# A change to a kernel

A Trainium2 kernel in Tile. Each change is traced through the code before it is run; then its result is given, and at the end why.

## The inputs

From the reference program:

~~~python
D_MODEL = 1024
BATCH = 1
SEQ = 256
DEPTH = 2
N_MIXERS = 2
N_HEADS = 16
HEAD_DIM = D_MODEL // N_HEADS
MOBA_BLOCK = 256
MOBA_TOPK = 3
Q_CHUNK = 32
ROPE_THETA = 10000.0
CONV_WIDTH = 3
D_FF = 2816
RMS_EPS = 1e-6
NEG_INF = -1e30
N_CONV_LAYERS = (DEPTH + 1) // 2
N_ATTN_LAYERS = DEPTH // 2
kernel_name = "hybrid_shortconv_moba_convffn"
_drawn_inputs = setup_inputs
def setup_inputs(seed: int = 0) -> dict:
    key = jax.random.key(seed)
    ks = jax.random.split(key, 16)
    D = D_MODEL
    f32 = jnp.float32
    def nrm(k, shape, scale):
        return jax.random.normal(k, shape, dtype=f32) * scale
    return {
        "x": nrm(ks[0], (BATCH, SEQ, D), 1.0),
        "mix_norm": 1.0 + nrm(ks[1], (DEPTH, D), 0.02),
        "sc_w_in": nrm(ks[2], (N_CONV_LAYERS, D, 3 * D), D ** -0.5),
        "sc_w_conv": nrm(ks[3], (N_CONV_LAYERS, CONV_WIDTH, D), CONV_WIDTH ** -0.5),
        "sc_w_out": nrm(ks[4], (N_CONV_LAYERS, D, D), D ** -0.5),
        "moba_w_qkv": nrm(ks[5], (N_ATTN_LAYERS, D, 3 * D), D ** -0.5),
        "moba_w_o": nrm(ks[6], (N_ATTN_LAYERS, D, D), D ** -0.5),
        "ffn_norm": 1.0 + nrm(ks[7], (DEPTH, D), 0.02),
        "ffn_w_up": nrm(ks[8], (DEPTH, D, 2 * D_FF), D ** -0.5),
        "ffn_w_conv": nrm(ks[9], (DEPTH, CONV_WIDTH, 2 * D_FF), CONV_WIDTH ** -0.5),
        "ffn_w_down": nrm(ks[10], (DEPTH, D_FF, D), D_FF ** -0.5),
        "final_norm": 1.0 + nrm(ks[11], (D,), 0.02),
    }
def setup_inputs(seed=0):
    import zlib
    import numpy as np
    out = dict(_drawn_inputs(seed))
    spreads = {}
    factors = {'ffn_norm': 3.469, 'final_norm': 2.827}
    for name, (base, spread) in spreads.items():
        noise = np.random.default_rng([zlib.crc32(name.encode()), seed]).standard_normal(out[name].shape)
        drawn = base * np.exp(spread * noise) if base else spread * noise
        out[name] = __import__('jax').numpy.asarray(drawn.astype(out[name].dtype))
    for name, factor in factors.items():
        out[name] = (out[name] * factor).astype(out[name].dtype)
    return out
~~~

## The kernel

This version passes the check below.

~~~python
from contextlib import ExitStack
from functools import partial
import numpy as np
import concourse.bass as bass
import concourse.tile as tile
from concourse import mybir
from concourse._compat import with_exitstack
F32 = mybir.dt.float32
F32R = mybir.dt.float32r
AF = mybir.ActivationFunctionType
ALU = mybir.AluOpType
P = 128
D = 1024
T = 256
DFF = 2816
NH = 16
HD = 64
ND = D // P
NF = DFF // P
EPS = 1e-6
NEG = -1e30
U = 1024
LAG_MIX = 3
LAG_FFN = 4
NG = 4
GROUPS = 4
LOADS = 4
SPLITS = 6
NBIG = 14
NT = 10
LINE = 128
INPUTS_AT = {0: 0, "out": 0, 1: 0, "down0": 0, 2: 0, "o": 0, 3: 0, "down1": 0}
NPS = 7
def in_turn(w):
    return w.reshape(*w.shape[:-1], -1, 2).swapaxes(-1, -2).reshape(w.shape)
WARM = 7
FIRST = [(0, ((0, 0),)), (0, ((0, 1), (0, 2)))]
FIRST += [(k, tuple((j, i) for i in range(3))) for k, j in ((0, 1), (1, 0), (1, 1))]
FIRST += [(k, tuple((j, i) for j in range(2) for i in range(3))) for k in range(2, ND)]
def weight_plan():
    plan = [("first", n) for n in range(len(FIRST))]
    for j in range(ND):
        if j > 1:
            plan += [("in", 0, 1, j), ("in", 0, 2, j), ("in", 0, 0, j)]
        if j >= LAG_MIX:
            plan.append(("out", 0, j - LAG_MIX))
    plan += [("out", 0, j) for j in range(ND - LAG_MIX, ND)]
    for layer in range(2):
        if layer == 1:
            for g in range(GROUPS):
                plan += [(n, g, half) for n in "qk" for half in range(2)]
                if g in (0, GROUPS - 1):
                    plan += [("v", g // 2, c) for c in range(4)]
            plan += [("o", m) for m in range(ND)]
        for j in range(NF):
            plan += [("up", layer, 0, j), ("up", layer, 1, j)]
            if j >= LAG_FFN:
                plan.append(("down", layer, j - LAG_FFN))
        plan += [("down", layer, j) for j in range(NF - LAG_FFN, NF)]
    return plan
PLAN = weight_plan()
INDEX = {k: i for i, k in enumerate(PLAN)}
NU = len(PLAN)
def weights_at(u, part):
    n = PLAN[u]
    if n[0] == "v" or n[:2] == ("down", 1):
        return 64
    if n[0] == "up" and n[1] == 1 and n[3] > LAG_FFN:
        return 16 if part == "lo" else 48
    second = {"first": n[1] % 2, "in": n[2:3] == (2,), "out": True, "down": False, "up": n[2:3] == (1,)}
    return 16 if second.get(n[0], n[-1] % 2) else 48
WIDTH = [P * len(FIRST[k[1]][1]) if k[0] == "first" else U for k in PLAN]
CHUNKS = [[0, 1, 2, 3, 4], [5, 6], [7, 8], [9, 10]]
while CHUNKS[-1][-1] + 1 < NU:
    _s = CHUNKS[-1][-1] + 1
    CHUNKS.append(list(range(_s, min(_s + 2, NU))))
CHUNK_OF = {u: (c, sum(WIDTH[v] for v in us if v < u)) for c, us in enumerate(CHUNKS) for u in us}
CHUNK_WIDTH = [sum(WIDTH[u] for u in us) for us in CHUNKS]
CHUNK_START = [P * sum(CHUNK_WIDTH[:c]) for c in range(len(CHUNKS))]
class InOrder:
    def __init__(self, tc, engine):
        self.tc, self.engine, self.last = tc, engine, None
    def __getattr__(self, name):
        f = getattr(self.engine, name)
        def call(*args, **kw):
            r = f(*args, **kw)
            if self.last is not None:
                self.tc.add_manual_dep(
                    r.ins,
                    self.last.name,
                    mybir.DependencyInfo(
                        mybir.DependencyClass.NoSync, mybir.DependencyReason.DATA
                    ),
                    reason="issue order",
                )
            self.last = r.ins
            return r
        return call
@with_exitstack
def trunk(ctx: ExitStack, tc: tile.TileContext, x, wall, small, ropes, masks, final, out):
    nc = tc.nc
    V, S, G, E, Q = (
        InOrder(tc, e) for e in (nc.vector, nc.scalar, nc.gpsimd, nc.tensor, nc.sync)
    )
    cp = ctx.enter_context(tc.tile_pool(name="cp", bufs=1))
    wp = ctx.enter_context(tc.tile_pool(name="wp", bufs=LOADS))
    ap_ = ctx.enter_context(tc.tile_pool(name="act", bufs=2))
    pp = ctx.enter_context(tc.tile_pool(name="pp", bufs=4, space=bass.MemoryType.PSUM))
    head = cp.tile([P, NG * ND + 2 * T], F32, name="head")
    gn_c = head[:, : NG * ND]
    xt = [head[:, NG * ND :].rearrange("p (a t) -> p a t", a=2)]
    xt += [cp.tile([P, 2, T], F32, name=f"xt{i}") for i in range(1, 4)]
    sm = cp.tile([P, 3 * ND + 2 * 3 * 2 * NF], F32, name="sm")
    rope = cp.tile([P, 3, T], F32, name="rope")
    mk = cp.tile([P, P + T], F32, name="mk")
    ones = cp.tile([P, P], F32, name="ones")
    eps = cp.tile([P, 80], F32, name="eps")[:, 0:1]
    ones_r = cp.tile([P, P + 80], F32R, name="ones_r")[:, :P]
    def line(pool, w, off=0, dtype=F32, **kw):
        return pool.tile([P, -(-(off + w) // LINE) * LINE], dtype, **kw)[:, off : off + w]
    class Turned:
        def __init__(self, places):
            self.columns = places.rearrange("p a i -> p i a")
            self.places = places
    def by_place(v):
        return v.rearrange("p (i a) -> p a i", a=2)
    def turned(**kw):
        return Turned(ap_.tile([P, T], F32R, **kw).rearrange("p (a i) -> p a i", a=2))
    def gain(i, m):
        return gn_c[:, i * ND + m : i * ND + m + 1]
    def mix_tap(t, j):
        o = t * ND + j
        return sm[:, o : o + 1]
    def ffn_tap(layer, t, half, j):
        o = 3 * ND + ((layer * 3 + t) * 2 + half) * NF + j
        return sm[:, o : o + 1]
    state = {"dma": 0, "split": 0}
    raw, hi, lo = {}, {}, {}
    def load_chunk(queue=None):
        c = state["dma"]
        state["dma"] += 1
        w = CHUNK_WIDTH[c]
        raw[c] = wp.tile([P, w], F32, name=f"raw{c}", tag="raw", bufs=LOADS)
        if queue is None:
            load_part(Q, c, 0, w)
    def load_part(queue, c, a, b):
        s = CHUNK_START[c]
        src = wall[s : s + P * CHUNK_WIDTH[c]].rearrange("(p f) -> p f", p=P)
        queue.dma_start(raw[c][:, a:b], src[:, a:b])
    def load_unit(queue, u):
        c, o = CHUNK_OF[u]
        load_part(queue, c, o, o + WIDTH[u])
    def load_x(queue, *ks):
        o = NG * ND
        a, b = o + ks[0] * T if ks[0] else 0, o + (ks[-1] + 1) * T
        if ks[-1] < 2:
            dst = head[:, a:b]
        else:
            dst = xt[ks[0] // 2][:, ks[0] % 2 : ks[-1] % 2 + 1, :].rearrange("p a t -> p (a t)")
        queue.dma_start(dst, x[:, a:b])
    def split_next(later=False):
        u = state["split"]
        if u >= NU:
            return
        state["split"] += 1
        c, o = CHUNK_OF[u]
        while state["dma"] <= min(c + LOADS - 1, len(CHUNKS) - 1):
            load_chunk()
        w = WIDTH[u]
        src = raw[c][:, o : o + w]
        at = {n: weights_at(u, n) for n in ("hi", "lo")}
        hi[u], lo[u] = (
            line(wp, U + 127 - at[n], at[n], F32R, name=f"{n}{u}", tag=n, bufs=SPLITS)[:, :w]
            for n in ("hi", "lo")
        )
        if u < 2:
            V.tensor_copy(hi[u], src)
            V.tensor_sub(lo[u], src, hi[u].bitcast(F32))
            if u == 0:
                scaled(0, (0,), nm0)
            return
        S.activation(hi[u], src, AF.Copy)
        low = partial(V.tensor_sub, lo[u], src, hi[u].bitcast(F32))
        if later:
            return low
        low()
    def unit(key):
        u = INDEX[key]
        while state["split"] <= u:
            split_next()
        return hi[u], lo[u]
    tasks = []
    def spawn(*gens):
        tasks.extend(gens)
    def slot(splits=1, ahead=True):
        for _ in range(splits if ahead else 0):
            split_next()
        def place(g):
            return g.__name__ != "gathered", (g.__name__ == "rotate") == ahead
        for g in sorted(tasks, key=place):
            if next(g, StopIteration) is StopIteration:
                tasks.remove(g)
        for _ in range(0 if ahead else splits):
            split_next()
    def bank(name, tag="b"):
        return pp.tile([P, 2, T], F32, name=name, tag=tag, bufs=4)
    class Norm:
        def __init__(self):
            self.xh, self.xl, self.sq, self.total = [None] * ND, [None] * ND, [], None
            self.plain, self.both = [None] * ND, [None] * ND
    def xslice(m):
        return xt[m // 2][:, m % 2, :]
    def square(i, pair, nm):
        nm.sq.append(pair_tile(f"sq{i}_{pair}"))
        S.activation(nm.sq[-1], xt[pair], AF.Square)
    def sum_squares(i, nm, early=False):
        if early:
            a = nm.sq[0]
            for pair in range(1, 4):
                V.tensor_add(a, a, nm.sq[pair])
                yield
        else:
            a, b, c, d = nm.sq
            V.tensor_add(a, a, b)
            V.tensor_add(c, c, d)
            yield
            V.tensor_add(a, a, c)
        total = half_tile(f"total{i}")
        V.tensor_add(total, a[:, 0, :], a[:, 1, :])
        nm.total = [
            ap_.tile([P, T], F32R, name=f"total{c}{i}", tag=f"total{c}", bufs=1) for c in "hl"
        ]
        V.tensor_copy(nm.total[0], total)
        V.tensor_sub(nm.total[1], total, nm.total[0].bitcast(F32))
    def scaled(i, ms, nm):
        for m in ms:
            tile_ = ap_.tile([P, 2 * T], F32R, name=f"x{i}_{m}", tag=f"x{m}", bufs=1)
            if i == 2:
                x_ = xslice(m).rearrange("p (a i) -> p a i", a=2)
                parts = tile_.rearrange("p (c a i) -> p c a i", c=2, a=2)
                nm.plain[m] = tuple(tile_[:, c * T : (c + 1) * T] for c in range(2))
            else:
                x_ = by_place(xslice(m))
                parts = tile_.rearrange("p (a c i) -> p c a i", c=2, a=2)
                nm.both[m] = tile_.rearrange("p (a i) -> p i a", a=2)
            xh, xl = (Turned(parts[:, c]) for c in range(2))
            h, l = xh.places, xl.places
            S.activation(h, x_, AF.Copy, scale=gain(i, m))
            V.scalar_tensor_tensor(
                l, x_, gain(i, m), h.bitcast(F32), op0=ALU.mult, op1=ALU.subtract
            )
            nm.xh[m], nm.xl[m] = xh.columns, xl.columns
    def prep(i, pair, nm, splits=2):
        scaled(i, (2 * pair, 2 * pair + 1), nm)
        if pair:
            square(i, pair - 1, nm)
        if pair == 3:
            square(i, pair, nm)
            sums = sum_squares(i, nm)
            next(sums)
            for _ in range(splits):
                split_next()
            next(sums, None)
    def table(func):
        t = line(ap_, 1, name="table", tag="table", bufs=1)
        S.activation(t, ones[:, 0:1], func)
    def finish_norm(i, nm, squared=False, tag="b"):
        ps = bank(f"ss{i}", tag=tag)
        for part, total in enumerate(nm.total):
            E.matmul(
                ps[:, 0, :], ones_r, total, start=part == 0, stop=part == 1, skip_group_check=True
            )
        rms = line(ap_, T, name=f"rms{i}", tag="rms", bufs=1)
        S.activation(rms, ps[:, 0, :], AF.Sqrt, bias=eps, scale=1.0 / D)
        nm.r = line(ap_, T, name=f"rstd{i}", tag="rstd", bufs=2)
        V.reciprocal(nm.r, rms)
        if squared:
            nm.r2 = ap_.tile([P, T], F32, name=f"rstd2{i}", tag="rstd2", bufs=1)
            V.tensor_mul(nm.r2, nm.r, nm.r)
    def by_token(nm):
        nm.rc = line(ap_, 2, name="rc", tag="rc", bufs=1)
        diagonal = half_tile("diagonal")
        for t in range(2):
            V.tensor_tensor_reduce(
                diagonal[:, :P], nm.r[:, t * P : (t + 1) * P], ident,
                op0=ALU.mult, op1=ALU.add, scale=1.0, scalar=0.0, accum_out=nm.rc[:, t : t + 1],
            )
    def passes(dst, w, a, start, stop):
        wh, wl = w
        ah, al = a
        kw = {"skip_group_check": True}
        E.matmul(dst, wh, ah, start=start, stop=False, **kw)
        E.matmul(dst, wh, al, start=False, stop=False, **kw)
        E.matmul(dst, wl, ah, start=False, stop=stop, **kw)
    def project(dst, w, nm, ks=range(ND), start=True):
        wh, wl = w
        for k in ks:
            s = slice(k * P, (k + 1) * P)
            passes(
                dst, (wh[:, s], wl[:, s]), (nm.xh[k], nm.xl[k]), start=start and k == 0, stop=k == ND - 1
            )
    def project_both(dst, w, nm, ks=range(ND)):
        wh, wl = w
        kw = {"skip_group_check": True}
        for k in ks:
            s = slice(k * P, (k + 1) * P)
            E.matmul(
                dst.rearrange("p c t -> p (c t)"), wh[:, s], nm.both[k], start=k == 0, stop=False, **kw
            )
            E.matmul(dst[:, 0, :], wl[:, s], nm.xh[k], start=False, stop=k == ND - 1, **kw)
    class Accum:
        def __init__(self, name):
            self.b = [bank(f"{name}{i}", tag="a") for i in range(4)]
        def add(self, key, a, first, last, ms=range(ND)):
            wh, wl = unit(key)
            for m in ms:
                s = slice(m * P, (m + 1) * P)
                passes(
                    self.b[m // 2][:, m % 2, :],
                    (wh[:, s], wl[:, s]),
                    a,
                    start=first and m % 2 == 0,
                    stop=last,
                )
        def finish(self, keys, parts, then):
            for pair in range(4):
                for m in (2 * pair, 2 * pair + 1):
                    for n, (key, a) in enumerate(zip(keys, parts)):
                        self.add(key, a, False, n == len(keys) - 1, [m])
                V.tensor_add(xt[pair], xt[pair], self.b[pair])
                if pair:
                    then(pair - 1)
            then(3)
    class TokenAccum:
        def __init__(self, name):
            self.b = [
                [bank(f"{name}{t}{h}").rearrange("p a t -> p (a t)") for h in range(2)]
                for t in range(2)
            ]
        def seed(self, t, h, x):
            S.activation(self.b[t][h], x, AF.Copy)
        def add(self, key, a, first, last, ts=range(2), cols=((0, 512), (512, D))):
            wh, wl = (w.rearrange("p (h a i) -> p h i a", h=2, a=2) for w in unit(key))
            kw = {"skip_group_check": True}
            for t in ts:
                ah, al = (v[:, t * P : (t + 1) * P] for v in a)
                for c0, c1 in cols:
                    s = (slice(None), c0 // 512, slice(c0 % 512 // 2, (c0 % 512 + c1 - c0) // 2))
                    if c0 == self.CUT:
                        dst = self.end
                    else:
                        dst = self.b[t][c0 // 512][:, c0 % 512 : c0 % 512 + c1 - c0]
                    E.matmul(dst, ah, wh[s], start=False, stop=False, **kw)
                    E.matmul(dst, al, wh[s], start=False, stop=False, **kw)
                    E.matmul(dst, ah, wl[s], start=False, stop=last, **kw)
        CUT = 768
        def finish(self, keys, parts, then):
            self.end = bank("end", tag="a")[:, 0, :]
            S.activation(self.end, self.b[1][1][:, self.CUT - 512 :], AF.Copy)
            both, last = ((0, 512), (512, D)), len(keys) - 1
            norm = self.norm(0, self.b[0], (0, 512, D))
            for n, (key, a) in enumerate(zip(keys, parts)):
                for cols in both:
                    self.add(key, a, False, n == last, [0], [cols])
                    if n == last:
                        next(norm)
            cuts = (0, 512, self.CUT, D)
            b = (self.b[1][0], self.b[1][1][:, : self.CUT - 512], self.end)
            norm = self.norm(1, b, cuts)
            for cols in zip(cuts, cuts[1:]):
                for n, (key, a) in enumerate(zip(keys, parts)):
                    self.add(key, a, False, n == last, [1], [cols])
                next(norm)
        def norm(self, t, b, cuts):
            ss, rms, r = (
                ap_.tile([P, 4], F32, name=f"{n}4_{t}", tag=f"{n}4", bufs=2)
                for n in ("ss", "rms", "r")
            )
            of = [pair_tile(f"of{t}{h}").rearrange("p a t -> p (a t)") for h in range(2)]
            of = [of[c // 512][:, c % 512 : c % 512 + e - c] for c, e in zip(cuts, cuts[1:])]
            gains = [gain_row[:, c:e] for c, e in zip(cuts, cuts[1:])]
            sq = pair_tile(f"sq4_{t}").rearrange("p a t -> p (a t)")
            last = len(b) - 1
            for n, v in enumerate(b):
                square = sq[:, : cuts[n + 1] - cuts[n]]
                S.activation(square, v, AF.Square, scale=D**-0.5, accum_out=ss[:, n : n + 1])
                if n == last:
                    break
                V.tensor_mul(of[n], v, gains[n])
                so_far = ss[:, n : n + 1]
                V.tensor_scalar(
                    ss[:, 3:4], so_far, EPS if n == 0 else ss[:, 3:4], None, op0=ALU.add
                )
                yield
            S.activation(rms[:, 0:1], ss[:, last : last + 1], AF.Sqrt, bias=ss[:, 3:4])
            V.reciprocal(r[:, 0:1], rms[:, 0:1])
            rows = out[t * P : (t + 1) * P]
            S.activation(of[0], of[0], AF.Copy, scale=r[:, 0:1])
            V.scalar_tensor_tensor(
                of[last], b[last], r[:, 0:1], gains[last], op0=ALU.mult, op1=ALU.mult
            )
            (S if t else Q).dma_start(rows[:, 0:512], of[0])
            Q.dma_start(rows[:, cuts[last] : D], of[last])
            if last == 2:
                V.tensor_scalar(of[1], of[1], r[:, 0:1], None, op0=ALU.mult)
                Q.dma_start(rows[:, cuts[1] : cuts[2]], of[1])
            yield
    def split_act(h, l, v):
        S.activation(h, v, AF.Copy)
        V.tensor_sub(l, v, h.bitcast(F32))
    def half_tile(name):
        return ap_.tile([P, T], F32, name=name, tag="t", bufs=NT)
    def pair_tile(name):
        return ap_.tile([P, 2, T], F32, name=name, tag="big", bufs=NBIG)
    def split_turned(name, v):
        h, l = (turned(name=name + c, tag="ps" + c, bufs=NPS) for c in "hl")
        split_act(h.places, l.places, by_place(v))
        return h.columns, l.columns
    def split_tiles(name, kind):
        return tuple(
            line(ap_, T, INPUTS_AT[kind], F32R, name=name + c, tag="ps" + c, bufs=NPS) for c in "hl"
        )
    def taps(*parts):
        for y, src, w in parts:
            S.activation(y, src, AF.Copy, scale=w(2))
        for t in (1, 0):
            o = 2 - t
            for y, src, w in parts:
                V.scalar_tensor_tensor(
                    y[:, o:], src[:, : T - o], w(t), y[:, o:], op0=ALU.mult, op1=ALU.add
                )
    V.memset(ones, 1.0)
    V.memset(eps, EPS)
    V.tensor_copy(ones_r, ones)
    for _ in range(4):
        load_chunk("by unit")
    load_unit(Q, 0)
    load_x(S, 0)
    load_unit(S, 1)
    load_unit(Q, 2)
    load_x(Q, 1)
    load_unit(Q, 3)
    load_unit(Q, 4)
    load_x(Q, 2)
    load_unit(Q, 5)
    load_x(Q, 3)
    load_unit(Q, 6)
    load_x(Q, 4, 5)
    load_unit(Q, 7)
    load_unit(Q, 8)
    load_x(Q, 6, 7)
    load_unit(Q, 9)
    load_unit(Q, 10)
    Q.dma_start(sm, small)
    ident = mk[:, 0:P]
    causal1 = mk[:, P : P + T]
    causal0 = causal1[:, P:T]
    table(AF.Sqrt)
    nm0 = nm = Norm()
    busy = bank("busy", tag="a")
    for _ in range(WARM):
        E.matmul(busy[:, 0, :P], ones, ones, start=True, stop=True)
    ys = {}
    def mix_cv(j, cv_ps, out_y):
        cn, cv, y = (half_tile(f"{n}{j}") for n in ("cn", "cv", "y"))
        V.tensor_mul(cn, cv_ps[:, 0, :], nm0.r2)
        V.tensor_mul(cv, cv_ps[:, 1, :], cn)
        yield
        taps((y, cv, lambda t: mix_tap(t, j)))
        G.tensor_mul(y, y, nm0.r)
        out_y.append(y)
    def mix_b(j, b_ps, in_y, wait=1):
        for _ in range(wait):
            yield
        yb = half_tile(f"yb{j}")
        V.tensor_mul(yb, b_ps[:, 0, :], in_y[0])
        yield
        ys[j] = split_turned(f"ys{j}", yb)
    firsts = [(bank(f"cv{j}", tag="a"), bank(f"b{j}", tag="a")) for j in range(2)]
    sums = sum_squares(0, nm, True)
    for n, (k, cols) in enumerate(FIRST):
        if k and cols[0] == (0, 0):
            scaled(0, (k,), nm)
            unit(("first", n))
            if k % 2 == 0:
                square(0, k // 2 - 1, nm)
            if k in (5, 7):
                next(sums)
        wh, wl = unit(("first", n))
        three = [(wh, nm.xh[k]), (wh, nm.xl[k]), (wl, nm.xh[k])]
        for w, x_ in three if n else three[::2] + three[1:2]:
            for c, (j, i) in enumerate(cols):
                E.matmul(
                    firsts[j][i // 2][:, i % 2, :],
                    w[:, c * P : (c + 1) * P],
                    x_,
                    start=k == 0 and w is wh and x_ is nm.xh[k] and i != 1,
                    stop=k == 7 and w is wl,
                    skip_group_check=True,
                )
    square(0, 3, nm)
    for _ in sums:
        pass
    for _ in range(3):
        split_next()
    finish_norm(0, nm, squared=True)
    for j, (cv_ps, b_ps) in enumerate(firsts):
        box = []
        spawn(mix_cv(j, cv_ps, box), mix_b(j, b_ps, box, 2 + j))
    for j in range(2, ND):
        cv_ps, b_ps, box = bank(f"cv{j}"), bank(f"b{j}"), []
        project(cv_ps[:, 0, :], unit(("in", 0, 1, j)), nm)
        slot(1 + (j in (4, 7)))
        project(cv_ps[:, 1, :], unit(("in", 0, 2, j)), nm, start=False)
        spawn(mix_cv(j, cv_ps, box))
        slot()
        project(b_ps[:, 0, :], unit(("in", 0, 0, j)), nm)
        spawn(mix_b(j, b_ps, box))
        slot()
        if j >= LAG_MIX:
            if j == LAG_MIX:
                acc = Accum("mo")
            acc.add(("out", 0, j - LAG_MIX), ys[j - LAG_MIX], j == LAG_MIX, False)
            slot()
    for j in range(ND - LAG_MIX, ND - 2):
        acc.add(("out", 0, j), ys[j], False, False)
        slot()
    while tasks:
        slot(0)
    nm = Norm()
    acc.finish(
        [("out", 0, j) for j in (ND - 2, ND - 1)],
        [ys[j] for j in (ND - 2, ND - 1)],
        lambda pair: prep(1, pair, nm),
    )
    def ffn(layer, nm, i, then):
        acc, ps = (TokenAccum if then is None else Accum)(f"fo{layer}"), {}
        gus = {}
        tag = "ab"[then is not None]
        gns = {}
        def gathered(j, h):
            S.activation(gns[j][:, h, :], gus[j][h][:, 1, :], AF.Copy)
            V.tensor_add(gns[j][:, h, :], gus[j][h][:, 0, :], gns[j][:, h, :])
            yield
        def whole(j):
            gn, y = gns.pop(j), pair_tile(f"gy{layer}_{j}")
            s, p = half_tile(f"s{layer}_{j}"), half_tile(f"p{layer}_{j}")
            V.tensor_mul(gn, gn, nm.r[:, None, :].to_broadcast([P, 2, T]))
            yield
            taps(*((y[:, h, :], gn[:, h, :], partial(ffn_tap, layer, half=h, j=j)) for h in range(2)))
            yield
            S.activation(s, y[:, 0, :], AF.Silu)
            V.tensor_mul(p, s, y[:, 1, :])
            yield
            if layer == 0:
                ps[j] = split_turned(f"ps{layer}_{j}", p)
                return
            ps[j] = split_tiles(f"ps{layer}_{j}", f"down{layer}")
            split_act(*ps[j], p)
        for j in range(NF):
            if layer == 0 and j == 2:
                Q.dma_start(rope, ropes)
                Q.dma_start(mk, masks)
            gu = gus[j] = [bank(f"gu{layer}_{j}_{h}", tag=tag) for h in range(2)]
            gns[j] = pair_tile(f"gn{layer}_{j}")
            wg, wu = unit(("up", layer, 0, j)), unit(("up", layer, 1, j))
            if j == 0:
                for ks in ((0, 1), (2, 3), (4, 5), (6, 7)):
                    project_both(gu[0], wg, nm, ks)
                    project_both(gu[1], wu, nm, ks)
                spawn(gathered(0, 0), gathered(0, 1))
                if then is None:
                    spawn(turn(acc))
                slot()
                slot()
            else:
                project_both(gu[0], wg, nm)
                spawn(gathered(j, 0))
                slot()
                project_both(gu[1], wu, nm)
                spawn(gathered(j, 1))
                if j == 1:
                    finish_norm(i, nm, tag=tag)
                    table(AF.Silu)
                    spawn(whole(0))
                spawn(whole(j))
                slot()
            if j >= LAG_FFN:
                acc.add(("down", layer, j - LAG_FFN), ps[j - LAG_FFN], j == LAG_FFN, False)
                slot()
        last = range(NF - 2 - (then is None), NF)
        for j in range(NF - LAG_FFN, last[0]):
            acc.add(("down", layer, j), ps[j], False, False)
            slot()
        while tasks:
            slot(0)
        table(AF.Sqrt)
        acc.finish([("down", layer, j) for j in last], [ps[j] for j in last], then)
    nm2 = Norm()
    ffn(0, nm, 1, lambda pair: prep(2, pair, nm2))
    nm = nm2
    vts = cp.tile([P, 2, NH, HD], F32, name="vts")
    vt = [vts[:, t] for t in range(2)]
    ohl = line(ap_, 4 * ND * T // 2, INPUTS_AT["o"], F32R, name="ohl", tag="ohl", bufs=1)
    ohl = ohl.rearrange("p (c g a t) -> p c g a t", c=2, a=2, t=T)
    qkr, probs, pts, os_, held = {}, {}, {}, {}, []
    def rotate(n, g, i, ps):
        a, b = pair_tile(f"{n}a{g}"), pair_tile(f"{n}b{g}")
        def product(dst, half, turns):
            V.tensor_mul(
                dst.rearrange("p c (a i) -> p c a i", a=2),
                by_place(ps[half][:, i, :])[:, None].to_broadcast([P, 2, 2, T // 2]),
                turns.rearrange("p c (a i) -> p c a i", a=2),
            )
        product(a, 0, rope[:, 1:3, :])
        yield
        product(b, 1, rope[:, 0:2, :])
        V.tensor_add(a, a, b)
        qkr[n, g] = a
    def group(g):
        ps = [bank(f"qk{g}_0"), None]
        for i, n in enumerate("qk"):
            if g == 0 and i == 0:
                ps[1] = bank(f"qk{g}_1")
                units = [unit((n, g, half)) for half in range(2)]
                for ks in ((0, 1), (2, 3), (4, 5), (6, 7)):
                    for half in range(2):
                        project(ps[half][:, 0, :], units[half], nm, ks)
            for half in range(2):
                if ps[half] is None:
                    ps[half] = bank(f"qk{g}_{half}")
                if g or i:
                    project(ps[half][:, i, :], unit((n, g, half)), nm, start=i == 0)
                if half == 0:
                    (held.append if g == 0 else spawn)(rotate(n, g, i, ps))
                slot(ahead=g < 2)
                yield
    def v_stage(half):
        vps = [bank(f"v{half}_{t}").rearrange("p a t -> p (a t)") for t in range(2)]
        for c in range(4):
            wh, wl = (
                w.rearrange("p (k a i) -> p k i a", k=2, a=2) for w in unit(("v", half, c))
            )
            for k2 in range(2):
                k = 2 * c + k2
                s = (slice(None), k2)
                for t in range(2):
                    ts_ = slice(t * P, (t + 1) * P)
                    xh, xl = (x_[:, ts_] for x_ in nm.plain[k])
                    kw = {"skip_group_check": True}
                    E.matmul(vps[t], xh, wh[s], start=k == 0, stop=False, **kw)
                    E.matmul(vps[t], xl, wh[s], start=False, stop=False, **kw)
                    E.matmul(vps[t], xh, wl[s], start=False, stop=k == 7, **kw)
            if c == 3:
                spawn(evac_v(half, vps))
            slot(ahead=half == 0)
            yield
    def evac_v(half, vps):
        for t in range(2):
            S.activation(
                vt[t][:, half * 8 : half * 8 + 8, :],
                vps[t].rearrange("p (h d) -> p h d", d=HD),
                AF.Copy,
                scale=nm.rc[:, t : t + 1],
            )
        yield
    SPANS = ((0, T, 1), (T, T + P, 0))
    def scores(g):
        q, k = qkr.pop(("q", g)), qkr.pop(("k", g))
        ps = [bank(f"s{g}_{h}", tag="a").rearrange("p a t -> p (a t)") for h in range(4)]
        for half in range(2):
            for c0, c1, t in SPANS:
                for h in range(4):
                    rows = slice(32 * h, 32 * h + 32)
                    E.matmul(
                        ps[h][:, c0:c1],
                        q[rows, half, t * P : (t + 1) * P],
                        k[rows, half, : c1 - c0],
                        start=half == 0 and t == 1,
                        stop=half == 1,
                        skip_group_check=True,
                    )
        spawn(softmax(g, ps))
        if g:
            next(tasks[-1])
    def softmax(g, ps):
        sm = [pair_tile(f"sm{g}_{h}").rearrange("p a t -> p (a t)") for h in range(4)]
        mx, nmx, sums, inv = (
            line(ap_, 8, name=f"{n}{g}", tag=n) for n in ("mx", "nmx", "sums", "inv")
        )
        parts = [(2 * h + t, h, slice(c0, c1)) for h in range(4) for c0, c1, t in SPANS]
        for c, h, cols in parts:
            V.tensor_tensor_reduce(
                sm[h][:, cols], ps[h][:, cols], causal1 if c % 2 else causal0,
                op0=ALU.add, op1=ALU.max, scale=1.0, scalar=NEG, accum_out=mx[:, c : c + 1],
            )
            if c % 4 == 2:
                two = slice(2 * h - 2, 2 * h + 2)
                V.tensor_scalar(nmx[:, two], mx[:, two], -(HD**-0.5), None, op0=ALU.mult)
        if g == 0:
            yield
        for c, h, cols in parts:
            v = sm[h][:, cols]
            S.activation(
                v, v, AF.Exp, bias=nmx[:, c : c + 1], scale=HD**-0.5, accum_out=sums[:, c : c + 1]
            )
        yield
        V.reciprocal(inv, sums)
        for c, h, cols in parts:
            v = sm[h][:, cols]
            V.tensor_scalar(v, v, inv[:, c : c + 1], None, op0=ALU.mult)
        probs[g] = sm
    def transpose(g):
        sm = probs.pop(g)
        pts[g] = []
        for h in range(4):
            pt = bank(f"pt{g}_{h}", tag="a").rearrange("p a t -> p (a t)")
            E.transpose(pt[:, 0:P], sm[h][:, T : T + P], ident)
            E.transpose(pt[:, P:T], sm[h][:, 0:P], ident)
            E.transpose(pt[:, T : T + P], sm[h][:, P:T], ident)
            sb = pair_tile(f"ptsb{g}_{h}").rearrange("p a t -> p (a t)")[:, : T + P]
            S.activation(sb, pt[:, : T + P], AF.Copy)
            pts[g].append(sb)
    def values(g, now=False):
        pt = pts.pop(g)
        o = bank(f"o{g}")
        for e in range(2):
            for t in range(2):
                for h in (2 * e, 2 * e + 1):
                    E.matmul(
                        o[h % 2 * HD : (h % 2 + 1) * HD, e, t * P : T],
                        vt[t][:, 4 * g + h, :],
                        pt[h][:, T * t : T * t + (T if t == 0 else P)],
                        start=e == 0 and t == 0,
                        stop=t == 1,
                        skip_group_check=True,
                    )
        hl = [ohl[:, c, g].rearrange("p e (a i) -> p e a i", a=2) for c in range(2)]
        for e in range(2):
            os_[2 * g + e] = tuple(v[:, e].rearrange("p a i -> p i a") for v in hl)
        def split_values():
            split_act(*hl, o.rearrange("p e (i a) -> p e a i", a=2))
            yield
        spawn(split_values())
        if now:
            next(tasks[-1])
    def stage(*gens):
        for g in gens:
            yield from g
    steps = stage(group(0), v_stage(0))
    for n, _ in enumerate(steps):
        if n == 2:
            finish_norm(2, nm)
            V.tensor_mul(rope, rope, nm.r[:, None, :].to_broadcast([P, 3, T]))
            spawn(*held)
            table(AF.Exp)
        if n == 5:
            by_token(nm)
        if n == 7:
            scores(0)
    for g in range(1, GROUPS):
        last = g == GROUPS - 1
        steps = stage(group(g), *([v_stage(1)] if last else []))
        for n, _ in enumerate(steps):
            if n == 0 and g > 1:
                scores(g - 1)
                values(g - 2)
            if n == 3:
                transpose(g - 1)
            if n == 4:
                scores(g)
    transpose(GROUPS - 1)
    ao = [bank(f"ao{pair}") for pair in range(2)]
    def part(m, ks):
        ps = ao[m // 2]
        wh, wl = unit(("o", m))
        for k in ks:
            s = slice(k * P, (k + 1) * P)
            passes(
                ps[:, m % 2, :],
                (wh[:, s], wl[:, s]),
                os_[k],
                start=m % 2 == 0 and k == 0,
                stop=k == ND - 1,
            )
    early = range(ND // 2)
    part(0, early)
    part(1, early)
    split_next()
    values(GROUPS - 2, True)
    values(GROUPS - 1, True)
    table(AF.Sqrt)
    part(2, early)
    ao += [bank(f"ao{pair}", tag="a") for pair in range(2, 4)]
    blocks = vts.rearrange("p t n d -> p (t n d)").rearrange("p (j m a) -> p j m a", m=ND, a=32)
    rest = {}
    def turn_pair(pair):
        V.transpose(
            blocks[:, :, 2 * pair : 2 * pair + 2, :].rearrange("p j m a -> p m j a"),
            xt[pair].rearrange("p m (j a) -> p m j a", a=32),
        )
    def turn(acc):
        turn_pair(3)
        yield
        rows = blocks.rearrange("p (t q) m a -> p t q (m a)", t=2)
        moved = rest["moved"]
        for i in range(4):
            for q in range(4):
                Q.dma_start(
                    moved[32 * q : 32 * q + 32, :, i * T : (i + 1) * T], rows[32 * i : 32 * i + 32, :, q]
                )
            if i % 2:
                yield
        for _ in range(3):
            yield
        for t in range(2):
            for h in range(2):
                acc.seed(t, h, moved[:, t, h * 2 * T : (h + 1) * 2 * T])
            yield
    nm = Norm()
    for pair in range(4):
        for m in (2 * pair, 2 * pair + 1):
            part(m, range(ND // 2 if m < 3 else 0, ND))
            if m % 2 == 0:
                low = split_next(later=True)
        V.tensor_add(xt[pair], xt[pair], ao[pair])
        low()
        scaled(3, (2 * pair, 2 * pair + 1), nm)
        slot()
        if pair:
            square(3, pair - 1, nm)
            turn_pair(pair - 1)
    square(3, 3, nm)
    for _ in sum_squares(3, nm):
        pass
    late = line(ap_, 4 * ND * T // 2, 0, F32, name="late", tag="ohl", bufs=1)
    rest["moved"] = late[:, : 2 * D].rearrange("p (t c) -> p t c", t=2)
    gain_row = late[:, 2 * D : 3 * D]
    Q.dma_start(gain_row, final.to_broadcast([P, D]))
    ffn(1, nm, 3, None)
def shape_constants():
    half = HD // 2
    inv = np.float32(10000.0) ** (-np.arange(half, dtype=np.float32) / np.float32(half))
    ang = np.arange(T, dtype=np.float32)[:, None] * inv.astype(np.float32)[None, :]
    cos, sin = np.cos(ang).T, np.sin(ang).T
    c4, s4 = np.concatenate([cos] * 4, 0), np.concatenate([sin] * 4, 0)
    ropes = np.stack([-s4, c4, s4], 1).astype(np.float32)
    masks = np.zeros((P, P + T), np.float32)
    masks[:, :P] = np.eye(P)
    row, col = np.arange(P)[:, None], np.arange(P)[None, :]
    masks[:, 2 * P : 3 * P] = np.where(col <= row, 0.0, NEG)
    return ropes, masks
def kernel(**inputs):
    import concourse.bacc as bacc
    from concourse.bass_utils import run_bass_kernel_spmd
    a = {k: np.asarray(v) for k, v in inputs.items()}
    order = np.arange(D).reshape(4, ND, 32).transpose(1, 0, 2).reshape(-1)
    for k in ("x", "mix_norm", "ffn_norm", "sc_w_out", "moba_w_o"):
        a[k] = a[k][..., order]
    for k in ("sc_w_in", "ffn_w_up", "moba_w_qkv"):
        a[k] = a[k][:, order]
    a["ffn_w_down"] = [a["ffn_w_down"][0][:, order], a["ffn_w_down"][1]]
    def columns(w, c):
        return w[:, c].reshape(ND, P, len(c)).transpose(1, 0, 2)
    def head_columns(base, g, half):
        h = base + 4 * g * HD + np.arange(4 * HD).reshape(4, 2, HD // 2)
        return h[:, half].reshape(-1)
    def weight(key):
        kind = key[0]
        if kind == "first":
            k, cols = FIRST[key[1]]
            w = a["sc_w_in"][0].reshape(ND, P, 3, ND, P)[k][:, [1, 2, 0]]
            return np.stack([w[:, i, j] for j, i in cols], 1)
        if kind == "in":
            return columns(a["sc_w_in"][0], key[2] * D + key[3] * P + np.arange(P))
        if kind == "out":
            return a["sc_w_out"][0][key[2] * P : (key[2] + 1) * P]
        if kind == "up":
            return columns(a["ffn_w_up"][key[1]], key[2] * DFF + key[3] * P + np.arange(P))
        if kind == "down":
            w = a["ffn_w_down"][key[1]][key[2] * P : (key[2] + 1) * P]
            return in_turn(w.reshape(P, 2, 512)) if key[1] else w
        if kind == "v":
            w = a["moba_w_qkv"][0][:, 2 * D + key[1] * 512 : 2 * D + (key[1] + 1) * 512]
            return in_turn(w.reshape(ND, P, 512)[2 * key[2] : 2 * key[2] + 2].transpose(1, 0, 2))
        if kind in "qk":
            return columns(a["moba_w_qkv"][0], head_columns(D * "qk".index(kind), *key[1:]))
        return columns(a["moba_w_o"][0], key[1] * P + np.arange(P))
    units = [np.ascontiguousarray(weight(k)).reshape(P, -1) for k in PLAN]
    wall = np.concatenate(
        [np.concatenate([units[u] for u in us], 1).reshape(-1) for us in CHUNKS]
    )
    gains = np.stack([a["mix_norm"][0], a["ffn_norm"][0], a["mix_norm"][1], a["ffn_norm"][1]])
    small = np.concatenate(
        [a["sc_w_conv"][0].reshape(3 * ND, P), a["ffn_w_conv"].reshape(2 * 3 * 2 * NF, P)]
    ).T
    ropes, masks = shape_constants()
    x = a["x"][0].T.reshape(ND, P, T).transpose(1, 0, 2).reshape(P, ND * T)
    arrays = {
        "x": np.concatenate([gains.reshape(NG * ND, P).T, x], 1),
        "wall": wall,
        "small": small,
        "ropes": ropes,
        "masks": masks,
        "final": a["final_norm"].reshape(1, D),
    }
    arrays = {k: np.ascontiguousarray(v) for k, v in arrays.items()}
    nc = bacc.Bacc("TRN2", target_bir_lowering=False, num_devices=1)
    args = [
        nc.dram_tensor(n, v.shape, mybir.dt.from_np(v.dtype), kind="ExternalInput").ap()
        for n, v in arrays.items()
    ]
    args.append(nc.dram_tensor("out", (T, D), F32, kind="ExternalOutput").ap())
    with tile.TileContext(nc) as tc:
        trunk(tc, *args)
    r = run_bass_kernel_spmd(nc, [arrays], core_ids=[0])
    got = np.asarray(r.results[0]["out"])
    return np.ascontiguousarray(got.reshape(1, T, D))
~~~

## The check

Each version is built for the chip and then run in the instruction-level simulator with its race detector on. The run must end, and the outputs must be finite and agree with the reference within bounds. A version can fail by a data race, a semaphore race, a deadlock, NaN or inf, wrong values, a read of memory that it has not written, or a refusal by the build. The simulator fills memory that was never written with NaN and refuses most reads of bytes that still belong to an earlier tile. Tile gives a tile its slot at its first write; tiles of one tag take their slots in the order in which the code first writes them, while other ready work may be reordered; a deadlock over slots is found when the kernel is built. The race detector takes semaphore waits and drains, with what follows from them, as order. Queue order serves between TensorE's matmuls and transposes, except in the row-tile case below; on another engine it does not order a compute instruction's write after an earlier compute instruction's read, whatever the distance. It also counts as data races, when nothing orders them, two engines on one PSUM bank and 32-partition quadrant, reads included; two matmuls from different row tiles of one tiling mode into one bank and quadrant; and two Pool instructions in which different Q7 cores both read or both write the same 16 partitions, the cores being counted from each operand's start partition. A wait on an engine's compute instruction covers its earlier compute instructions. Most reads of SBUF or PSUM bytes last written under another tensor's name are refused, padding included.

## Change 1, to the kernel above

~~~diff
--- before.py
+++ after.py
@@ -327,6 +327,8 @@
                 for m in (2 * pair, 2 * pair + 1):
                     for n, (key, a) in enumerate(zip(keys, parts)):
                         self.add(key, a, False, n == len(keys) - 1, [m])
+                if pair < 2:
+                    split_next()
                 V.tensor_add(xt[pair], xt[pair], self.b[pair])
                 if pair:
                     then(pair - 1)
~~~

### Trace

1. The diff has one hunk, in `Accum.finish`. After the matmuls of pair 0 and pair 1, and before `V.tensor_add(xt[pair], ...)`, it calls `split_next()`. This touches `state["split"]`, tags `hi` and `lo` (6 slots each), tag `raw` (4 slots), and the S, V and Q queues. `finish` runs twice through `Accum`: mixer 0 and FFN layer 0. No shape or PSUM tile changes.

2. Operands: each added split is the ordinary `S.activation(hi[u], src, AF.Copy)` plus `V.tensor_sub`, SBUF to SBUF, with `raw` loaded beforehand. For unit 40, chunk 18, the loop loads up to chunk 21, replacing chunk 17, whose units 37 and 38 are already split. For unit 41, chunk 22 replaces chunk 18, whose units 39 and 40 are split by then. The operands and loads close.

3. Unit numbers: `first` is 0–10; j=2 is 11–13; j=3 is 14–17; out4 is 33, out5 34, out6 35, out7 36. FFN layer 0 up units for j=0..3 are 37–44. For j=4..21 there are three units each, 45–98. Down18..down21 are 99, 100, 101 and 102, and layer 1 begins at 103.

4. Split count at the mixer's `finish`: 11 after `first`, 14 after the three extra. Then 17 (j=2), 21, 26 (five splits at j=4), 30, 34, 39 (five at j=7), and 40 after out5. Units 34–39 fill the slots.

5. Does the first `finish` lock? Unit 40 replaces 34, which is finished. Unit 41 replaces 35 (out6), still needed by the pair 2 and 3 matmuls. Those matmuls read `ys[6]` and `ys[7]`, complete after `while tasks: slot(0)`, and accumulate into banks already held. TensorE needs nothing queued behind split 41 on S, so it advances and frees the slot. This one closes.

6. `prep` at pair 3 then splits 42 and 43, giving 44 where it was 42. Unit 43 replaces 37, read at FFN j=0. Those matmuls need `nm.both`, whose `scaled` calls come before the splits, and two free `b` banks. It closes.

7. The lead of two persists: 46 after j=0, 52 after j=3, 106 after j=21 (18×3 more). In the middle, j=10: base 63, state 70. Split 70 replaces 64, the next up unit; split 71 replaces 65, down6; split 72 replaces 66, the next iteration's up unit. `ps[6]` came from `whole(6)` at j=7, and the `gu` banks need only `gathered` steps already issued. It closes.

8. The tail of layer 0, by hand. `whole(21)` has four segments: the multiply by `nm.r`, taps, Silu with product, and `split_turned`. It is spawned before the second slot of j=21, so segment 1 runs there and segment 2 in the third slot. After down18, `slot()` does split 106 (replacing 100), then segment 3. After down19, `slot()` does split 107 first, then segment 4, because `ahead=True` puts splits before tasks.

9. What does split 107 require? Units 102–106 hold five slots and are all still needed, so unit 101, down20, must be released. Its last readers are the m=7 matmuls in `acc.finish`.

10. What do those matmuls require? `finish` runs, for each m, `zip(keys, parts)`: down20 at m=0, then down21 at m=0, then down20 at m=1. The wrapper `InOrder` fixes this order on E. The down21 matmul at m=0 reads `ps[21]`, written by segment 4's `split_act`. Its `S.activation(h, v, AF.Copy)` is chained by `InOrder` behind the S activation of split 107.

11. The cycle: `hi107` awaits the release of `hi101`; that awaits down20 at m=1..7; those follow down21 at m=0 on E; that awaits `ps[21]`; and that follows `hi107` on S. Reordering cannot break it, since each same-engine link is an explicit dependency. With the old counts this slot split 105, replacing the finished unit 99, so no cycle existed.

12. The mixer's early split only delays S, while the layer 0 tail closes a loop over slots independent of timing. The forecast is a deadlock over tag `hi`, found when the kernel is built, ahead of any simulated value or race.

Verdict before the run: it deadlocks (chance of passing: 4 in 100).

### Result

The version deadlocked.

~~~text
DeadlockException: Deadlock detected!
Tile hi107_3348 (needed by I-3350, InstActivation from kernel.py::86) is waiting for a slot of tag 'hi' of pool 'wp' (bufs=6); all of that tag's slots are held by hi101_3149, hi102_3187, hi103_3218, hi104_3242, hi105_3282, hi106_3316.
Tile raw56_3387 (needed by I-3388, InstDMACopy from kernel.py::86) is waiting for a slot of tag 'raw' of pool 'wp' (bufs=4); all of that tag's slots are held by raw52_3147, raw53_3216, raw54_3280, raw55_3346.
If the tiles on a line above must be live at the same time, raise bufs= for their tag or give some of them another tag.
  line 916, in kernel: with tile.TileContext(nc) as tc:
~~~

## Trying a fix

Step 11 found it: hi107_3348 is its split 107, hi101_3149 its down20; the raw56_3387 line follows from the halted S split. Both added splits must displace later ones: the two that prep makes at pair 3, so every count outside finish returns to its old value.

~~~diff
--- before.py
+++ after.py
@@ -251,5 +251,5 @@
             )
             nm.xh[m], nm.xl[m] = xh.columns, xl.columns
-    def prep(i, pair, nm, splits=2):
+    def prep(i, pair, nm, splits=0):
         scaled(i, (2 * pair, 2 * pair + 1), nm)
         if pair:
~~~

The mixer's finish now ends at 42 and FFN layer 0 reaches its own finish at 106, as before the change. There split 106 replaces finished 100; 107 replaces 101, whose remaining matmuls have ps[20], ps[21] and their banks ready. The count leaves at 108, so attention never splits 133 before values, where it would wait for o0. The remaining risk is a semaphore race from the moved waits on S and V. Chance of passing: 89 in 100.

The patched version passed the check.

The run confirms that the build ends and the check passes with 106 units split before layer 0's `finish` and 108 after it; the patched version was not run on a chip. The patch cures the fault and keeps both early splits, but gives up the lead they built and `prep`'s splits between its sums. "must displace" holds for the counts, not for `prep`: the two `slot()` calls of layer 0's tail could drop the mixer's two instead, but the two that layer 0's own `finish` adds must then still be dropped, or the count leaves at 110 and attention splits 133 before `values`.

## Why change 1 failed

A tile of tag `hi` that takes the slot of a unit still in use must not be queued ahead of an instruction which that unit's last reader needs. This rests on the code's `SPLITS = 6`, on `InOrder` and on the message. Before the change the count protected this slot: its split replaced a unit whose matmuls had all been issued.

On a chip. The build stops while the instructions are being ordered, so no program exists and nothing reaches a chip.

The trace in hindsight. Steps 8 to 11 decided it, and the numbers of step 9 hold. The patched version keeps the lead from outliving `finish`.

Step 2 is false: "For unit 40, chunk 18, the loop loads up to chunk 21". Unit 39 is also in chunk 18 and had already loaded chunk 21, so unit 40 loads nothing.

Step 12 is false: "The mixer's early split only delays S". The two mixer splits are the lead of two that step 7 had counted, and layer 0's own `finish` splits come after the blocked one.

To carry over. When an added prefetch shifts a running count over a fixed number of slots, carry the shift to the end of the later phases. There, check whether the evicted unit's last reader waits on an instruction queued behind the prefetch on the same ordered engine.
